# A change to a kernel

A Trainium2 kernel in Tile. Each change is traced through the code before it is run; then its result is given, and at the end why.

## The inputs

From the reference program:

~~~python
D_MODEL = 1024
BATCH = 1
SEQ = 2048
DEPTH = 1
DEC_BATCH = 8
DEC_SEQ = 8
PAST_LEN = 4096
PAGE_SIZE = 128
D_MIX = D_MODEL
HD_A = 64
H_A = (D_MIX // 2) // HD_A
D_A = H_A * HD_A
H_B = 4
DV_B = (D_MIX - D_A) // H_B
DK_B = DV_B // 2
D_B = H_B * DV_B
GATE_RANK = 16
GATE_TAU = 16.0
GLA_CHUNK = 64
DILATED = ((128, 1), (512, 4), (2048, 16))
MAX_WINDOW = 2048
BAND_BLOCK = 128
ROPE_THETA = 10000.0
EPS = 1e-6
SPLIT_SIZES = (D_A, D_A, D_A, H_B * DK_B, H_B * DK_B, D_B, GATE_RANK, D_A, D_B)
D_IN = sum(SPLIT_SIZES)
kernel_name = 'hymba_dilated_swa_gla_step'
_drawn_inputs = setup_inputs
def setup_inputs(seed: int = 0) -> dict:
    key = jax.random.key(seed)
    ks = jax.random.split(key, 13)
    win = min(MAX_WINDOW, PAST_LEN)
    nrm = lambda kk, shape, scale: scale * jax.random.normal(kk, shape, dtype=jnp.float32)
    return {
        'x_prompt': nrm(ks[0], (BATCH, SEQ, D_MODEL), 1.0),
        'x_sample': nrm(ks[1], (DEC_BATCH, DEC_SEQ, D_MODEL), 1.0),
        'cache_k_win': nrm(ks[2], (DEPTH, DEC_BATCH, win, H_A, HD_A), 1.0),
        'cache_v_win': nrm(ks[3], (DEPTH, DEC_BATCH, win, H_A, HD_A), 1.0),
        'state_gla': nrm(ks[4], (DEPTH, DEC_BATCH, H_B, DK_B, DV_B), 1.0),
        'norm_w': 1.0 + nrm(ks[5], (DEPTH, D_MODEL), 0.02),
        'w_in': nrm(ks[6], (DEPTH, D_MODEL, D_IN), D_MODEL ** -0.5),
        'w_gate_up': nrm(ks[7], (DEPTH, GATE_RANK, H_B * DK_B), GATE_RANK ** -0.5),
        'b_gate': nrm(ks[8], (DEPTH, H_B * DK_B), 0.1),
        'q_norm_w': 1.0 + nrm(ks[9], (DEPTH, HD_A), 0.02),
        'k_norm_w': 1.0 + nrm(ks[10], (DEPTH, HD_A), 0.02),
        'gla_norm_w': 1.0 + nrm(ks[11], (DEPTH, DV_B), 0.02),
        'w_out': nrm(ks[12], (DEPTH, D_MIX, D_MODEL), D_MIX ** -0.5),
    }
def setup_inputs(seed=0):
    import zlib
    import numpy as np
    out = dict(_drawn_inputs(seed))
    spreads = {}
    factors = {'q_norm_w': 62.511, 'gla_norm_w': 18.548}
    for name, (base, spread) in spreads.items():
        noise = np.random.default_rng([zlib.crc32(name.encode()), seed]).standard_normal(out[name].shape)
        drawn = base * np.exp(spread * noise) if base else spread * noise
        out[name] = __import__('jax').numpy.asarray(drawn.astype(out[name].dtype))
    for name, factor in factors.items():
        out[name] = (out[name] * factor).astype(out[name].dtype)
    return out
~~~

## The kernel

This version passes the check below. Parts that the changes do not touch are left out, as marked.

~~~python
from contextlib import ExitStack
import concourse.bass as bass
import concourse.tile as tile
from concourse import mybir
from concourse._compat import with_exitstack
F32 = mybir.dt.float32
F32R = mybir.dt.float32r
F16 = mybir.dt.float16
BF16 = mybir.dt.bfloat16
I32 = mybir.dt.int32
AF = mybir.ActivationFunctionType
ALU = mybir.AluOpType
AX = mybir.AxisListType
PSUM = bass.MemoryType.PSUM
DRAM = bass.MemoryType.DRAM
P = 128
# ... lines 17 to 22 left out
NS = 64
# ... lines 24 to 33 left out
BLOCKS = {
# ... lines 35 to 39 left out
    "vb": (2048, 512),
# ... lines 41 to 43 left out
def tile_hymba(ctx: ExitStack, tc: tile.TileContext, A: dict):
    nc = tc.nc
    PE, ACT, DVE, POOL, SP = nc.tensor, nc.scalar, nc.vector, nc.gpsimd, nc.sync
# ... lines 47 to 69 left out
    x_p = A["x_prompt"].rearrange("b s d -> (b s) d")
    x_s = A["x_sample"].rearrange("b s d -> (b s) d")
    w_in = A["w_in"][0]
    w_out = A["w_out"][0]
    y_p = A["y_prompt"].rearrange("b s d -> (b s) d")
    y_s = A["y_sample"].rearrange("b s d -> (b s) d")
    kw_p = A["k_win_prompt"].rearrange("l b s h d -> (l b s) (h d)")
    vw_p = A["v_win_prompt"].rearrange("l b s h d -> (l b s) (h d)")
    kn_s = A["k_new_sample"].rearrange("l b s h d -> (l b s) (h d)")
    vn_s = A["v_new_sample"].rearrange("l b s h d -> (l b s) (h d)")
# ... lines 80 to 84 left out
    ident = const("ident", [P, P], A["c_ident"])
    nw = const("nw", [P, KT], A["norm_w"][0].rearrange("(k p) -> p k", p=P))
# ... lines 87 to 95 left out
    def rsqrt(pool, out, ss, scale, n, w, tag, factor=1.0, eng=None):
# ... lines 97 to 99 left out
        (eng or DVE).tensor_scalar(v[:n], ss, scale, EPS, ALU.mult, ALU.add)
# ... lines 101 to 104 left out
        if w == 1:
            DVE.tensor_scalar(a[:n], r[:n], r[:n], half, ALU.mult, ALU.mult)
            DVE.tensor_scalar(a[:n], a[:n], v[:n], 1.5, ALU.mult, ALU.add)
            DVE.tensor_scalar(out, a[:n], r[:n], None, ALU.mult)
            return
        if eng is not None:
            eng.tensor_tensor(a[:n], r[:n], r[:n], ALU.mult)
            eng.tensor_tensor(a[:n], a[:n], v[:n], ALU.mult)
            eng.tensor_scalar(a[:n], a[:n], half, 1.5, ALU.mult, ALU.add)
# ... lines 114 to 117 left out
        DVE.scalar_tensor_tensor(out, a[:n], 1.5, r[:n], ALU.add, ALU.mult)
    class gla_core:
# ... lines 120 to 134 left out
        def turn(self):
# ... lines 136 to 138 left out
            POOL.tensor_tensor(prod[:C], zqk[:C, :, 0:256], zqk[:C, :, 256:512], ALU.mult)
            dd = gt.tile([P, nch * 4], F32, name=f"dd_{tagp}", tag="dd")
            DVE.tensor_reduce(
                dd[:C], prod[:C].rearrange("p c (h d) -> p (c h) d", d=64), AX.X, ALU.add
            )
            keep, two = self.keep
            Ac = self.Ac = keep.tile(
                [P, nch * 4, 64], F32, name=f"Ac_{tagp}", tag="A", bufs=two
            )
            POOL.tensor_tensor(
                Ac[:C],
                ident64[:C].unsqueeze(1).to_broadcast([C, nch * 4, 64]),
                dd[:C].unsqueeze(2).to_broadcast([C, nch * 4, 64]),
# ... lines 152 to 156 left out
            POOL.memset(gT[:], 1.0)
            pg = ps_p.tile([P, 512], F32, name=f"pg_{tagp}", tag="PT")
            for c in range(nch):
                PE.transpose(pg[:16, c * C : (c + 1) * C], zg[:C, c, :], ident[:C, :C])
            ACT.activation(gT[:16, :], pg[:16, :n], AF.Copy)
            for c in range(nch):
                pt = ps_p.tile([P, 512], F32, name=f"ptg_{tagp}_{c}", tag="PT")
                for i in range(4):
                    PE.transpose(
# ... lines 166 to 173 left out
        def decay(self):
# ... lines 175 to 177 left out
            for p in range(2):
                PE.matmul(
# ... lines 180 to 190 left out
            for p in range(2):
                DVE.tensor_tensor_scan(
                    b[:, p, :], self.scan_m[:, :n], la[:, p, :], 0.0, ALU.mult, ALU.add
# ... lines 194 to 196 left out
        def front(self, li):
# ... lines 198 to 203 left out
            dec = POOL.tensor_tensor(
                dv, bv, bv[:, :, 0:1, B - 1 : B].to_broadcast([P, M, 2, B]), ALU.subtract
# ... lines 206 to 208 left out
            for i, (rows, half) in enumerate(
                ((slice(0, P), 0), (slice(0, 64), 1), (slice(64, P), 1))
# ... lines 211 to 219 left out
            que = DVE.tensor_tensor(
                qbd[:, :, :n].rearrange("p i (m B) -> p i m B", B=B),
                qv[:, :, 1, :].unsqueeze(1).to_broadcast([P, 2, M, B]), ev[:, 1:3], ALU.mult,
            )
            st["pins"] = (dec.ins, que.ins)
        def back(self, li):
# ... lines 226 to 229 left out
            if B == 64:
                for c in range(nch):
                    for p in range(2):
                        PE.matmul(
# ... lines 234 to 242 left out
            for c in range(nch):
                for p in range(2):
                    o = (c * 2 + p) * 64
                    for k0 in range(0, C, 64):
                        PE.matmul(
# ... lines 248 to 252 left out
            DVE.copy_predicated(
                Ac[:C].rearrange("p g (m two B) -> p g m two B", two=2, B=B)[:, :, :, 1, :],
                self.mask[:C, li].bitcast(I32).unsqueeze(1)
                .to_broadcast([C, nch * 4, 32]).rearrange("p g (m B) -> p g m B", B=B),
                sc[:C, : nch * 128].rearrange("p (g m B) -> p g m B", g=nch * 4, B=B),
            )
        def queries(self):
            qe = self.qe = self.keep[0].tile(
                [P, 2, self.n], F32, name=f"qe_{self.tagp}", tag="qe", bufs=1
            )
            POOL.tensor_tensor(qe[:], self.qT, self.eb[:], ALU.mult)
# ... lines 264 to 268 left out
        def decayed(self, seg):
# ... lines 270 to 273 left out
            POOL.tensor_tensor(
                kd[:].rearrange("p a c -> p (a c)").rearrange("p (m s) -> p m s", s=seg),
                bv[:, :, seg - 1 : seg].to_broadcast([P, m, seg]), bv, ALU.subtract,
            )
            ACT.activation(kd[:], kd[:], AF.Exp, scale=1.0 / 16.0)
            POOL.tensor_tensor(kd[:], kd[:], self.kT, ALU.mult)
        def turned(self):
            gt, ps_t, C, nch, kd = self.keep[0], self.pools[2], self.C, self.nch, self.kd
            pt = ps_t.tile([P, 512], F32, name=f"ptk_{self.tagp}", tag="O")
            for c in range(nch):
                for p in range(2):
                    o = (c * 2 + p) * P
                    PE.transpose(pt[:C, o : o + P], kd[:, p, c * C : (c + 1) * C], ident[:])
            kdt = self.kdt = gt.tile([P, nch, 256], F32, name=f"kdt_{self.tagp}", tag="kdt", bufs=1)
            DVE.tensor_copy(kdt[:C].rearrange("p c f -> p (c f)"), pt[:C, : nch * 256])
    def gla_out(gt, O, n, row0, tagp, ss):
        ob = gt.tile([P, 512], F32, name=f"ob_{tagp}", tag="ob", bufs=2)
        ACT.activation(ob[:n], O[:n], AF.Copy)
# ... lines 292 to 315 left out
        while any(any(q is p for p in parts) for q in until):
# ... lines 317 to 324 left out
    ck, cv = (A[n_][0].rearrange("b w h d -> b w (h d)") for n_ in ("cache_k_win", "cache_v_win"))
    W = S
    with ExitStack() as c1:
        ps_Y, ps_S, ps_P, ps_O = (
            c1.enter_context(tc.tile_pool(name=f"ps_{n}", bufs=2, space=PSUM)) for n in "YSPO"
# ... lines 330 to 334 left out
        def right(stack, name, bufs):
            return stack.enter_context(
                tc.tile_pool(name=name, bufs=bufs, side="right", reuse_waits="tile")
# ... lines 338 to 357 left out
        def split(out, in_, f):
# ... lines 359 to 363 left out
            else:
                ACT.activation(f, in_, AF.Copy, scale=P_SCALE)
                ACT.activation(h, f, AF.Copy)
                POOL.tensor_tensor(l, f, h, ALU.subtract)
        def attend(tag, nh, nb, scores, mask, vf, nmf, denf, OT, pre=None, post=None, neg=-1.0):
            w = nb * P
            t = {}
            def qk():
                s_ps = ps_S.tile([P, 512], F32, name=f"s_{tag}", tag="S")
                s = t["s"] = sp.tile([P, 512], F32, name=f"p_{tag}", tag="s")
                for i in range(nh):
                    prods = scores(i)
                    for n, (q, k) in enumerate(prods):
                        PE.matmul(
# ... lines 378 to 382 left out
                for i in range(nh):
                    sl = slice(i * w, (i + 1) * w)
                    DVE.tensor_tensor_reduce(
                        s[:, sl], s_ps[:, sl], mask, neg, BIG, ALU.add, ALU.min, nmf(i)
# ... lines 387 to 390 left out
            def tr():
                p_ps = ps_P.tile([P, 512], F32, name=f"t_{tag}", tag="PT")
                for i in range(nh * nb):
                    PE.transpose(
# ... lines 395 to 399 left out
                w_ = slice(0, nh * w)
                split([pt[:, c, w_] for c in range(2)], p_ps[:, w_], t["s"][:, w_])
                yield
            def pv():
                for i in range(nh):
                    o_ = OT(i)
                    for n in range(2 * nb):
                        b, c = divmod(n, 2)
                        PE.matmul(
# ... lines 409 to 416 left out
        def added(out, O):
            o4 = O.rearrange("p (h c d) -> p h c d", c=2, d=HD)
# ... lines 419 to 421 left out
            DVE.tensor_tensor(out, o4[:, :, 0], l[:], ALU.add)
# ... lines 423 to 438 left out
        def prep(t):
# ... lines 440 to 472 left out
            for half in range(2):
                pt = ps_P.tile([P, 512], F32, name=f"ptx_{u}_{half}", tag="PT")
                for i in range(4):
                    k = 4 * half + i
                    PE.transpose(
# ... lines 478 to 494 left out
        def spread_max(v, tag):
            pt = ps_P.tile([P, 512], F32, name=f"mx_{tag}", tag="PT")
            PE.transpose(pt[:1, 0:P], v, ident[:])
            m = sm.tile([1, 1], F32, name=f"mm_{tag}", tag="mm")
            DVE.tensor_reduce(m[:], pt[:1, 0:P], AX.X, ALU.max)
            PE.matmul(
                pt[:, P : P + 1], ident[:1, :1].to_broadcast([1, P]), m[:], start=True, stop=True
# ... lines 502 to 573 left out
        def qk_take(nm_, i, g, z, inv, n, t, row0):
            if i == 0:
# ... lines 576 to 578 left out
                SP.dma_start(cs[:n], A["c_rope"][row0 : row0 + n])
                heads[t] = zs, ss, cs
            zs, ss, cs = heads[t]
            sq = zp.tile([P, 512], F32, name=f"sq_{nm_}_{t}", tag="z1")
            ACT.activation(sq[:n], z, AF.Square, scale=inv[:n])
            ACT.activation(zs[:n, i], z, AF.Copy, scale=inv[:n])
            DVE.tensor_reduce(
                ss[:n, i * NH : (i + 1) * NH], sq[:n].rearrange("p (h d) -> p h d", h=NH),
                AX.X, ALU.add,
            )
            return i == g - 1
        def qk_post(names, n, t):
# ... lines 591 to 594 left out
            rsqrt(sm, rs[:n, : g * NH], ss[:n, : g * NH], 1.0 / HD, n, g * NH, tag, eng=POOL)
            i0 = "qk".index(names[0])
            ct = sm.tile([P, 2, 2, 64], F32, name=f"ct_{tag}", tag="ct", bufs=1)
            POOL.tensor_tensor(
                ct[:n, :, :g], cs[:n].unsqueeze(2).to_broadcast([n, 2, g, 64]),
# ... lines 600 to 605 left out
            POOL.tensor_tensor(
                t1[:n, :g].rearrange("p g (h d) -> p g h d", h=NH),
                zs[:n, :g].rearrange("p g (h d) -> p g h d", h=NH),
                ct[:n, 0, :g].unsqueeze(2).to_broadcast([n, g, NH, 64]), ALU.mult,
            )
            for i in range(2):
                POOL.tensor_tensor(
                    t24[:, :, :, i, :], z4[:, :, :, 1 - i, :],
                    ct[:n, 1, :g, 32 * i : 32 * i + 32].unsqueeze(2).to_broadcast([n, g, NH, 32]),
                    ALU.mult,
                )
            DVE.tensor_tensor(t1[:n, :g], t1[:n, :g], t2[:n, :g], ALU.add)
            DVE.tensor_tensor(
                t2[:n, :g].rearrange("p g (h d) -> p (g h) d", h=NH),
                t1[:n, :g].rearrange("p g (h d) -> p (g h) d", h=NH),
                rs[:n, : g * NH].unsqueeze(2).to_broadcast([n, g * NH, 64]), ALU.mult,
# ... lines 622 to 624 left out
        def post(name, z, inv, n, t):
            done.add((name, t))
            row0 = S if t == "s" else t * P
            rows = slice(row0, row0 + n)
# ... lines 629 to 637 left out
            elif name == "g1":
# ... lines 639 to 645 left out
            elif name == "vb":
# ... lines 647 to 687 left out
        def sample_sum(acc, w, hs, c0, ncol):
            prods = [(part, k) for k in range(KT) for part in range(2)]
            for i, (part, k) in enumerate(prods):
                PE.matmul(
# ... lines 692 to 696 left out
            DVE.tensor_tensor(a[:, :ncol], a[:, :ncol], acc[:NS, :ncol], ALU.add)
# ... lines 698 to 714 left out
        def unit(m, pp, br, x):
            oc = slice(pp * 264, (pp + 1) * 264)
# ... lines 717 to 725 left out
            T = {}
# ... lines 727 to 748 left out
            def OT(i):
                if "O" not in T:
                    T["O"] = ps_O.tile([P, 512], F32, name=f"O_{br}_{m}_{pp}_{x}", tag="O")
                return T["O"][:, i * P : i * P + P]
            def post():
                added(T["o"][:, :, 0:64], T["O"][:])
# ... lines 755 to 757 left out
            for a in range(2):
                def scores(i, a=a):
                    k = kk[:, 4 * pp + 2 * a + i]
                    if br == 2:
                        k = k[:, x] if nb == 2 else k[:, x, m % 2]
                        qs = slice(x, 512, 4)
                    else:
# ... lines 765 to 767 left out
                        qs = slice(P * x, P * x + P)
# ... lines 769 to 786 left out
        def branch3(r):
            T = T3[r]
# ... lines 789 to 801 left out
            def OT(a, i):
                if ("O", a) not in T:
                    T["O", a] = ps_O.tile([P, 512], F32, name=f"O3_{r}_{a}", tag="O")
                return T["O", a][:, i * P : i * P + P]
            def post(a):
                o = T["o", a]
                added(o[:, :, 0:64], T["O", a][:])
# ... lines 809 to 829 left out
        def dot(out, kt, qt, tag):
            sk = sk_state["pool"]
            pr = sk.tile([P, 512], F32, name=f"pr_{tag}", tag="pr", bufs=1)
            POOL.tensor_tensor(pr[:], kt, qt, ALU.mult)
            sum_of(out, pr)
        def sum_of(out, pr):
            DVE.tensor_reduce(
                out, pr[:].rearrange("p (u k d) -> p u k d", u=2, k=4), AX.X, ALU.add
# ... lines 838 to 840 left out
        def sample_keys(b, t):
            sk = sk_state["pool"]
            qt = sk_state["q", t] = sk.tile([P, 512], F32, name=f"qb_{b}_{t}", tag="qbc")
            SP.dma_start(qt[:], q_s[8 * b + t : 8 * b + t + 1, :].to_broadcast([P, 512]))
# ... lines 845 to 871 left out
        for n_ in gmax:
            POOL.memset(gmax[n_][:], 0.28)
# ... lines 874 to 880 left out
        for k in range(4, KT):
            SP.dma_start(nwo[:, k : k + 1], A["gla_norm_w"][0].rearrange("(k p) -> p k", p=P))
        m3w = at1.tile([P, 384], F32, name="m3w")
        SP.dma_start(m3w[:], A["c_m3"])
        m3c = at1.tile([P, 384], F32, name="m3c")
        POOL.tensor_scalar(
# ... lines 887 to 894 left out
        for nm_, src in (("q", A["q_norm_w"]), ("k", A["k_norm_w"])):
            i = "qk".index(nm_)
            w = tabs[:, 0, i]
            SP.dma_start(w, src.to_broadcast([P, 64]))
            for half in range(2):
                SP.dma_start(
                    tabs[:, 1, i, 32 * half : 32 * half + 32],
                    src[:, 32 - 32 * half : 64 - 32 * half].to_broadcast([P, 32]),
# ... lines 903 to 946 left out
        def project(name, tiles):
            w, inv = loaded[name]
            _, ncol = BLOCKS[name]
            halves = [(name, 0, ncol)] if name != "g" else [("g0", 0, 272), ("g1", 272, 256)]
            for t in tiles:
# ... lines 952 to 954 left out
                for part, o0, nc_ in halves:
# ... lines 956 to 959 left out
                    else:
                        hi, lo = hT[t]
                        z = acc[:, :nc_]
                        cols = slice(o0, o0 + nc_)
                        for k in range(KT):
                            for i, (a_, p_) in enumerate(((hi, 0), (hi, 1), (lo, 0))):
                                PE.matmul(
# ... lines 967 to 1042 left out
        weave(host, att, [chain(load_w("g"), load_w("vb")), 4 * KT], [dots(), len(side) + 3])
# ... lines 1044 to 1047 left out
        gst, gl, gt, gc = (
            c_gla.enter_context(tc.tile_pool(name=n_, bufs=b_, reuse_waits="tile"))
            for n_, b_ in (("gst", 1), ("gl", 2), ("gt", 1), ("gc", 1))
        )
        gpools = (gl, gt, ps_O, ps_S, ps_P)
# ... lines 1053 to 1055 left out
        def gla_tables():
            SP.dma_start(wgu[:16, :], A["w_gate_up"][0])
            SP.dma_start(wgu[16:17, :], A["b_gate"])
            SP.dma_start(scan_m[:], A["c_scan"])
            for r0 in (0, 64):
                SP.dma_start(
                    masks[r0 : r0 + 64], A["c_gmask"][r0 : r0 + 64, :, r0 // 2 : r0 // 2 + 32]
# ... lines 1063 to 1065 left out
        for lst, nm_, shape, m, eng in (
            (st["E"], "E", [P, 3, 256], 2, DVE), (st["ks"], "ks", [P, 512], 3, DVE),
            (st["qbd"], "qbd", [P, 2, 256], 3, DVE), (Sbd, "Sbd", [P, 2, 256], 2, POOL),
# ... lines 1069 to 1074 left out
        POOL.memset(full[:], 0.0)
        mixed = set()
        ob_ss = kp.tile([P, 4 * (NT + 1)], F32, name="ob_ss")
        POOL.memset(ob_ss[:], 1.0)
# ... lines 1079 to 1081 left out
        def chunk(core, gc):
            c, r0 = gc % 2, gc * P
            ebv = core.eb[:].rearrange("p a (c s) -> p a c s", s=P)
            vb = vbs.pop(gc)
            old, new = Sbd[gc % 2], Sbd[(gc + 1) % 2]
            U = ps_O.tile([P, 512], F32, name=f"U_{gc}", tag="O")
            for h in range(4):
                p, j = divmod(h, 2)
                PE.matmul(
                    U[64 * j : 64 * j + 64, p * P : (p + 1) * P],
                    core.kdt[:, c, 64 * h : 64 * h + 64], vb[:, h * P : (h + 1) * P],
                    start=True, stop=True,
                )
            O = ps_O.tile([P, 512], F32, name=f"O_{gc}", tag="O")
            for p in range(2):
                if gc:
                    PE.matmul(
                        O[:, p * 256 : (p + 1) * 256], core.qe[:, p, c * P : (c + 1) * P],
                        old[:, p, :], start=True, stop=False,
                    )
                for j in range(2):
                    h = 2 * p + j
                    PE.matmul(
                        O[:, h * P : (h + 1) * P], full[:, c * 4 + h, :],
                        vb[:, h * P : (h + 1) * P], start=(gc == 0), stop=(gc == 0 or j == 1),
                    )
            for p in range(2):
                for j in range(2):
                    sl = slice(64 * j, 64 * j + 64)
                    DVE.scalar_tensor_tensor(
                        new[sl, p, j * P : (j + 1) * P], old[sl, p, j * P : (j + 1) * P],
                        ebv[sl, p, c, P - 1 : P],
                        U[sl, p * P : (p + 1) * P], ALU.mult, ALU.add,
                    )
            gla_out(gt, O, P, r0, f"c{gc}", at_heads(gc))
            mixed.add(gc)
        vbs = {}
        def fetch_vb(gc):
            vb = vbs[gc] = gl.tile([P, 512], F32, name=f"vb_{gc}", tag="vb")
            SP.dma_start(vb[:], vb_d[gc * P : (gc + 1) * P, :])
        def upto(name, t):
            while (name, t) not in done:
                yield WAIT
        def gla_prompt():
            NE, NL = S // 256, len(LEVELS)
            cores = [
                gla_core(gpools, st, 256 * e, 256, P, LEVELS, scan_m, masks, f"e{e}", full)
                for e in range(NE)
            ]
            cores[0].load()
            yield from upto("g0", 1)
            cores[0].load_gates()
            gla_tables()
            yield
            cores[0].turn()
            yield
            cores[0].decay()
            yield
            for e in range(NE + 1):
                core = cores[e] if e < NE else None
                last = cores[e - 1] if e else None
                nxt = cores[e + 1] if e + 1 < NE else None
                for s in range(NL + 2):
                    if core and s < NL:
                        core.front(s)
                    if last and s == 0:
                        last.turned()
                        for c in range(2):
                            yield from upto("vb", 2 * e - 2 + c)
                            fetch_vb(2 * e - 2 + c)
                    if core and s >= 2:
                        core.back(s - 2)
                    if last and s in (1, 2):
                        chunk(last, 2 * e - 3 + s)
                    if not core:
                        if s == 2:
                            return
                        yield
                        continue
                    if s == 3 and nxt:
                        yield from upto("g0", 2 * e + 3)
                        nxt.load()
                        nxt.load_gates()
                    if s == 5 and nxt:
                        nxt.turn()
                    if s == 6 and nxt:
                        nxt.decay()
                    if s == 7:
                        core.queries()
                        core.decayed(P)
                    if s == 8:
                        core.filled()
                    yield
        def sample_gla():
            while "dots" not in mixed:
                yield WAIT
            c_sg = ExitStack()
            g1 = c_sg.enter_context(tc.tile_pool(name="sg1", bufs=1, reuse_waits="tile"))
            scn = g1.tile([P, NS], F32, name="scan_s")
            SP.dma_start(scn[:], A["c_scan_s"])
            bm = g1.tile([NS, 8], F32, name="bm")
            SP.dma_start(bm[:], A["c_bm"])
            yield from upto("g0", "s")
            yield from upto("vb", "s")
            vb = g1.tile([NS, 512], F32, name="vb_s")
            SP.dma_start(vb[:], vb_d[S : S + NS, :])
            own = g1.tile([P, 512], F32, name="own", tag="vx")
            DVE.memset(own[:], 0.0)
            E, ks, qbd = (
                own[:, 0:192].rearrange("p (i c) -> p i c", i=3), own[:, 192:320],
                own[:, 320:448].rearrange("p (i c) -> p i c", i=2),
            )
            own = {"wgu": wgu, "E": [E] * 2, "ks": [ks] * 3, "qbd": [qbd] * 3}
            core = gla_core(
                gpools, own, S, NS, NS, LEVELS[:3], scn, masks, "smp", keep=(g1, 1)
# ... lines 1197 to 1202 stand in the diff
            yield
            for li in range(3):
                core.front(li)
                yield
                core.back(li)
            core.queries()
            core.decayed(8)
# ... lines 1210 to 1216 stand in the diff
                qxs = g1.tile([P, 8, 72], F32, name=f"qxs_{p}", tag="qxs")
                POOL.memset(qxs[:], 0.0)
# ... lines 1219 to 1244 stand in the diff
                SP.dma_start(ob_d[S : S + NS, p * 256 : (p + 1) * 256], ob[:])
                for j in range(2):
                    h = 2 * p + j
                    jk = gt.tile([P, P], BF16, name=f"obq_s{h}", tag="obq", bufs=2)
                    ACT.activation(
                        jk[:NS], ob[:, j * P : (j + 1) * P], AF.Square,
# ... lines 1251 to 1262 stand in the diff
                            vb[:, h * P : (h + 1) * P].unsqueeze(1).to_broadcast([NS, 4, P]),
# ... lines 1264 to 1282 stand in the diff
        def late_dots():
            for _ in range(6):
                yield
            scs = []
            sk_state["pool"] = c_sk.enter_context(
                tc.tile_pool(name="sk3", bufs=2, reuse_waits="tile")
            )
            todo = [(b, t) for b in range(6, 8) for t in (0, 4, 1, 5, 2, 6, 3, 7)]
            prods, sums = [], []
            for i in range(len(todo) + 2):
                while "pins" not in st:
                    yield WAIT
                with ExitStack() as order:
                    for p_ in st["pins"]:
                        order.enter_context(tc.issue_after(p_))
                    for out, pr in sums:
                        sum_of(out, pr)
                    if i > 1 and todo[i - 2][1] == 7:
                        keep_scores(todo[i - 2][0], scs.pop(0))
                    if i < len(todo):
                        sample_keys(*todo[i])
                    sums = []
                    if 0 < i <= len(todo):
                        b, t = todo[i - 1]
                        if t == 0:
                            scs.append(sk_state["pool"].tile(
                                [P, 2, 64], F32, name=f"sck_{b}", tag="sc"
                            ))
                        out = scs[-1][:].rearrange("p g (u t k) -> p g t u k", u=2, t=8)[:, :, t]
                        for g, k_ in ((1, sk_state["k3", t]), (0, sk_state["k2", t % 4])):
                            pr = sk_state["pool"].tile(
                                [P, 512], F32, name=f"pr{g}_{b}_{t}", tag="pr", bufs=4
                            )
                            POOL.tensor_tensor(pr[:], k_[:], sk_state["q", t][:], ALU.mult)
                            sums.append((out[:, g], pr))
                yield
            c_sk.close()
            mixed.add("dots")
        def beginning():
            for _ in range(15):
                yield
        gla_all = [chain(beginning(), gla_prompt()), 74]
        late = [late_dots(), 25]
        host = [rest("g", "vb"), steps("g") + steps("vb")]
        fetch = [load_w("gb"), 2 * KT + 1]
        left = weave(host, gla_all, fetch, late, until=[host, fetch])
        late = [[late[0], 2] for g, n in left if g is late[0]]
        late.append([sample_gla(), 32])
        gla_all = [gla_all[0], 32]
        host = [rest("gb"), steps("gb")]
        fetch = [chain(load_w("o0"), load_w("o1")), 4 * KT + 2]
        left = weave(host, gla_all, fetch, *late, until=[gla_all, *late])
        assert len(left) == 2
        host, fetch = left
        fin = Sbd[NT % 2]
        for h in range(4):
            p, j = divmod(h, 2)
            SP.dma_start(
                A["state_gla_prompt"][0, 0, h], fin[64 * j : 64 * j + 64, p, j * P : (j + 1) * P]
            )
        c_gla.close()
        cb = c1.enter_context(tc.tile_pool(name="cb", bufs=2, reuse_waits="tile"))
        cb1 = c1.enter_context(tc.tile_pool(name="cb1", bufs=1, reuse_waits="tile"))
        place = lambda t: slice(0, 1) if t == "s" else slice(t + 1, t + 2)
        p2, smx, smxa = (cb1.tile([P, NT + 1], F32, name=n_) for n_ in ("p2", "smx", "smxa"))
        va = cb1.tile([P, 2], F32, name="va")
        for i, c_ in enumerate((2048.0 / M_SCALE, 1.0 / (P_SCALE * W_SCALE * H_SCALE * V_SCALE))):
            DVE.tensor_scalar(va[:, i : i + 1], powers["v"][:], c_, None, ALU.mult)
        ob_rs = cb1.tile([P, 4 * (NT + 1)], F32, name="ob_rs")
        rsqrt(cb1, ob_rs[:], ob_ss[:], 1.0 / 128.0, P, 4 * (NT + 1), "ob")
        def scales(c):
            DVE.tensor_scalar(p2[:, c], gmax["a"][:, c], va[:, 0:1], None, ALU.mult)
            DVE.tensor_scalar(
                p2[:, c], gmax["b"][:, c], 11.4 / M_SCALE, p2[:, c], ALU.mult, ALU.max
            )
            power(p2[:, c], p2[:, c])
            DVE.reciprocal(smx[:, c], p2[:, c])
            DVE.tensor_scalar(smxa[:, c], smx[:, c], va[:, 1:2], None, ALU.mult)
        def gates(t, n, rows):
            pool, tag = (cb1, "zs") if t == "s" else (cb, "z")
# ... lines 1363 to 1377 left out
        def normed(t, n, rows):
# ... lines 1379 to 1382 left out
            for h in range(4):
                s = slice(h * P, (h + 1) * P)
# ... lines 1385 to 1393 left out
        def turned(tag, mt):
            mhl = cb.tile([P, 2, KT, P], F16, name=f"mh_{tag}", tag="mh")
            for a in range(2):
                pt = ps_S.tile([P, KT, P], F16, name=f"tm_{tag}_{a}", tag="S")
                for k in range(KT):
                    PE.transpose(pt[:, k, :], mt[:, a, k * P : (k + 1) * P], ident16[:])
                ACT.activation(mhl[:, a], pt[:], AF.Copy)
            return mhl[:, 0], mhl[:, 1]
        def sample_parts(mix):
            n = NS
            mh = cb.tile([P, KT, P], F16, name="mh_s", tag="mh")
            for half in (1, 0):
                pt = ps_P.tile([P, 512], F32, name=f"mt_s_{half}", tag="PT")
                for i in range(4):
                    k = 4 * half + i
                    PE.transpose(
# ... lines 1410 to 1416 left out
        def finish(tag, n, mixed_parts, xsrc, ydst):
# ... lines 1418 to 1425 left out
            for nh in range(2):
                cs = slice(512 * nh, 512 * nh + 512)
# ... lines 1428 to 1436 left out
                for i, (k, a_, part) in enumerate(prods):
                    PE.matmul(
# ... lines 1439 to 1443 left out
                for r0 in range(0, P, n):
                    DVE.scalar_tensor_tensor(
                        x[:n, cs], Y[r0 : r0 + n], inv[:n], x[:n, cs], ALU.mult, ALU.add
# ... lines 1447 to 1449 left out
        def combine(t):
            rows = slice(t * P, (t + 1) * P)
# ... lines 1452 to 1463 left out
            DVE.tensor_tensor(
                w[:], nm, mn[:].unsqueeze(1).to_broadcast([P, 3, NH]), ALU.subtract
# ... lines 1466 to 1468 left out
            DVE.tensor_reduce(mn[:], dw[:].rearrange("p g h -> p h g"), AX.X, ALU.add)
            DVE.reciprocal(mn[:], mn[:])
            DVE.scalar_tensor_tensor(
                w[:], w[:], smxa[:, place(t)], mn[:].unsqueeze(1).to_broadcast([P, 3, NH]),
# ... lines 1473 to 1476 left out
            for g, eng in ((0, DVE), (1, POOL), (2, POOL)):
                t_ = cb1.tile([P, NH, HD], F32, name=f"tc_{t}_{g}", tag=f"t{g}")
                eng.tensor_tensor(
                    t_[:], oc[:, g, :, 0:64],
                    w[:, g].unsqueeze(2).to_broadcast([P, NH, HD]), ALU.mult,
                )
                ts_.append(t_)
            DVE.tensor_tensor(ts_[0][:], ts_[0][:], ts_[1][:], ALU.add)
            POOL.tensor_tensor(ts_[0][:], ts_[0][:], ts_[2][:], ALU.add)
# ... lines 1486 to 1511 left out
        def prompt_out():
            for t in range(NT):
                rows = slice(t * P, (t + 1) * P)
                if t == NT // 2:
                    at_s = slice(S, S + NS)
# ... lines 1517 to 1537 left out
        SP.dma_start(hm[:], A["c_hm"])
        P3x = ss1.tile([P, 4, 8, 36], F32, name="P3x")
        POOL.memset(P3x[:], 0.0)
        P2x = ss1.tile([P, 4, 4, 36], F32, name="P2x")
        POOL.memset(P2x[:], 0.0)
        qx = ss1.tile([P, 4, 8, 32], F32, name="qx")
        POOL.memset(qx[:], 0.0)
# ... lines 1545 to 1548 left out
        def sample_new():
            for nm_, src in (("q", q_d), ("k", k_d)):
# ... lines 1551 to 1553 left out
                for p in range(4):
                    PE.transpose(
# ... lines 1556 to 1561 left out
                else:
                    qv = qx[:].rearrange("p a b (t k) -> p a (b t) k", k=4)
                    for j in range(2):
                        js = slice(64 * j, 64 * j + 64)
                        for i in range(2):
                            DVE.tensor_copy(qv[js, i::2, :, 2 * i + j], ptv[js, i::2])
        def sample_pair(bp):
# ... lines 1569 to 1572 left out
            R = ps_O.tile([P, 512], F32, name=f"R_{bp}", tag="O")
            Scg = ss1.tile([P, 4, 2, 32], F32, name=f"Scg_{bp}", tag="Scg")
            POOL.tensor_copy(
# ... lines 1576 to 1578 left out
            for g in range(2):
                PE.transpose(
# ... lines 1581 to 1583 left out
            def scores(out, keys):
                for i in range(2):
                    for u, bb in QUADS:
                        PE.matmul(
# ... lines 1588 to 1594 left out
            for bb in range(2):
# ... lines 1596 to 1599 left out
                for p in range(4):
                    PE.transpose(
# ... lines 1602 to 1609 left out
            SP.dma_start(sm_[:], A["c_smask"][bp])
            mc = ss1.tile([P, 64], F32, name=f"mc_{bp}", tag="smc")
            SP.dma_start(mc[:], A["c_smult"][bp])
            pr = ss1.tile([P, 448], F32, name=f"spr_{bp}", tag="spr")
            sml = ss1.tile([P, 4], F32, name=f"sml_{bp}", tag="sml")
            DVE.tensor_tensor_reduce(
                pr[:], R[:, :448], sm_[:], -1.0, BIG, ALU.add, ALU.min, sml[:, 0:1]
# ... lines 1617 to 1622 left out
            DVE.tensor_tensor_reduce(
                pr[:, 384:], pr[:, 384:], mc[:], 1.0, 0.0, ALU.mult, ALU.add, sml[:, 2:3]
            )
            DVE.tensor_tensor(sml[:, 3:4], sml[:, 1:2], sml[:, 2:3], ALU.add)
            DVE.reciprocal(sml[:, 3:4], sml[:, 3:4])
            yield
            T = ps_P.tile([P, 512], F32, name=f"T_{bp}", tag="PT")
            for g in range(3):
                PE.transpose(T[:, g * P : (g + 1) * P], pr[:, g * P : (g + 1) * P], ident[:])
            PE.transpose(T[:NS, 384:512], pr[:, 384:448], ident[:])
# ... lines 1633 to 1647 left out
            OS = ps_O.tile([P, 512], F32, name=f"OS_{bp}", tag="O")
            def values(ps, vs_, i):
                for x, (u, bb) in enumerate(QUADS):
                    PE.matmul(
# ... lines 1652 to 1681 left out
            DVE.tensor_tensor(
                t_[:].rearrange("p (h d) -> p h d", h=4),
                OS[:, 0:256].rearrange("p (h d) -> p h d", h=4),
                hm[:].unsqueeze(2).to_broadcast([P, 4, HD]), ALU.mult,
            )
            oo = ss1.tile([P, HD], F32, name=f"soo_{bp}", tag="soo")
            DVE.tensor_reduce(oo[:], t_[:].rearrange("p (h d) -> p d h", h=4), AX.X, ALU.add)
# ... lines 1689 to 1695 left out
        def sample_attention():
# ... lines 1697 to 1699 left out
            mixed.add("attended")
        weave(out, [sample_attention(), 4 * 16])
_INS = [
    "x_prompt", "x_sample", "cache_k_win", "cache_v_win", "state_gla", "norm_w", "w_in",
# ... lines 1704 to 1741 left out
    row = np.arange(128)
# ... lines 1743 to 1753 left out
        same = (2 * bp + bb)[:, None] == kb[None, :]
# ... lines 1755 to 1783 left out
~~~

## The check

Each version is built for the chip and then run in the instruction-level simulator with its race detector on. The run must end, and the outputs must be finite and agree with the reference within bounds. A version can fail by a data race, a semaphore race, a deadlock, NaN or inf, wrong values, a read of memory that it has not written, or a refusal by the build. The simulator fills memory that was never written with NaN and refuses most reads of bytes that still belong to an earlier tile. Tile gives a tile its slot at its first write; tiles of one tag take their slots in the order in which the code first writes them, while other ready work may be reordered; a deadlock over slots is found when the kernel is built.

## Change 1, to the kernel above

~~~diff
--- before.py
+++ after.py
@@ -1197,6 +1197,13 @@
             )
             core.load()
             core.load_gates()
+            s0 = A["state_gla"][0]
+            S0 = [g1.tile([P, 8, P], F32, name=f"S0_{p}") for p in range(2)]
+            for h in range(4):
+                SP.dma_start(
+                    S0[h // 2][64 * (h % 2) : 64 * (h % 2) + 64],
+                    s0[:, h].rearrange("b k v -> k b v"),
+                )
             core.turn()
             yield
             core.decay()
@@ -1210,7 +1217,6 @@
             core.turned()
             yield
             qe, eb, kdt, Am = core.qe, core.eb, core.kdt, core.Ac
-            s0 = A["state_gla"][0]
             so = A["state_gla_sample"][0]
             ebv = eb[:].rearrange("p a (b t) -> p a b t", t=8)
             for p in range(2):
@@ -1219,26 +1225,19 @@
                 POOL.tensor_copy(
                     qxs[:, :, 0:8], qe[:, p, :].rearrange("p (b t) -> p b t", t=8)
                 )
-                S0 = g1.tile([P, 8, 256], F32, name=f"S0_{p}", tag="S0")
-                POOL.memset(S0[:], 0.0)
-                for j in range(2):
-                    SP.dma_start(
-                        S0[64 * j : 64 * j + 64, :, j * P : (j + 1) * P],
-                        s0[:, 2 * p + j].rearrange("b k v -> k b v"),
-                    )
                 yield
                 qxp = qxs[:].rearrange("p b s -> p (b s)")
                 O = ps_O.tile([P, 512], F32, name=f"O_s{p}", tag="O")
-                for bt in range(8):
-                    PE.matmul(
-                        O[:NS, 0:256], qxp[:, 64 * bt : 64 * bt + 64],
-                        S0[:, bt, :], start=(bt == 0), stop=False,
-                    )
                 for j in range(2):
-                    h = 2 * p + j
+                    h, js = 2 * p + j, slice(64 * j, 64 * j + 64)
+                    for bt in range(8):
+                        PE.matmul(
+                            O[:NS, j * P : (j + 1) * P], qxp[js, 64 * bt : 64 * bt + 64],
+                            S0[p][js, bt, :], start=(bt == 0), stop=False,
+                        )
                     PE.matmul(
                         O[:NS, j * P : (j + 1) * P], Am[:NS, h, :],
-                        vb[:, h * P : (h + 1) * P], start=False, stop=(j == 1),
+                        vb[:, h * P : (h + 1) * P], start=False, stop=True,
                     )
                 ob = g1.tile([NS, 256], F32, name=f"ob_s{p}", tag="ob")
                 ACT.activation(ob[:], O[:NS, 0:256], AF.Copy)
@@ -1251,12 +1250,12 @@
                         accum_out=at_heads("s")[:NS, h : h + 1],
                     )
                 yield
-                for j in range(2):
-                    h = 2 * p + j
-                    js = slice(64 * j, 64 * j + 64)
-                    sd = S0[js, :, j * P : (j + 1) * P]
-                    for q in range(2):
-                        sq = sd[:, 4 * q : 4 * q + 4, :]
+            for p in range(2):
+                for q in range(2):
+                    sq = S0[p][:, 4 * q : 4 * q + 4, :]
+                    U = ps_O.tile([P, 512], F32, name=f"U_s{p}{q}", tag="O")
+                    for j in range(2):
+                        h = 2 * p + j
                         vx = g1.tile([NS, 4, P], F32, name=f"vx_{h}_{q}", tag="vx")
                         POOL.tensor_tensor(
                             vx[:],
@@ -1264,19 +1263,26 @@
                             bm[:, 4 * q : 4 * q + 4].unsqueeze(2).to_broadcast([NS, 4, P]),
                             ALU.mult,
                         )
-                        POOL.tensor_tensor(
-                            sq, sq,
-                            ebv[js, p, 4 * q : 4 * q + 4, 7:8].to_broadcast([64, 4, P]), ALU.mult
+                        PE.matmul(
+                            U[64 * j : 64 * j + 64], kdt[:NS, 0, 64 * h : 64 * h + 64], vx[:],
+                            start=True, stop=True,
                         )
-                        U = ps_O.tile([P, 512], F32, name=f"U_s{h}{q}", tag="O")
-                        PE.matmul(
-                            U[js], kdt[:NS, 0, 64 * h : 64 * h + 64], vx[:], start=True, stop=True
-                        )
-                        DVE.tensor_tensor(
-                            sq, sq, U[js].rearrange("p (b v) -> p b v", b=4), ALU.add
-                        )
-                        yield
-                    SP.dma_start(so[:, h].rearrange("b k v -> k b v"), sd)
+                        if j == 0:
+                            POOL.tensor_tensor(
+                                sq, sq,
+                                ebv[:, p, 4 * q : 4 * q + 4, 7:8].to_broadcast([P, 4, P]),
+                                ALU.mult,
+                            )
+                            yield
+                    DVE.tensor_tensor(
+                        sq, sq, U[:].rearrange("p (b v) -> p b v", b=4), ALU.add
+                    )
+                    yield
+                for j in range(2):
+                    SP.dma_start(
+                        so[:, 2 * p + j].rearrange("b k v -> k b v"),
+                        S0[p][64 * j : 64 * j + 64],
+                    )
             c_sg.close()
             yield
         c_sk = ExitStack()
~~~

### Trace

1. The hunks, in order.
- Hunk 1 adds two tiles `S0_0`, `S0_1`, each `[P, 8, P]` fp32, in pool `g1` (`bufs=1`), with no `tag=`. Four SP DMAs load head h into `S0[h // 2]`, partitions `64*(h%2)` to +64.
- Hunk 2 moves the name `s0` up.
- Hunk 3 removes the `[P, 8, 256]` tile of tag "S0", its memset and its loads. The `O` matmuls become one accumulation group per j, with K=64 operands on partitions `js`, writing columns `j*P` of one `ps_O` tile.
- Hunk 4 moves the state update into a second `for p` loop. `U` is now one tile per (p, q), tag "O".
- Hunk 5 has two matmuls write the halves of `U`. The decay and the add cover 128 partitions, and the stores follow the q loop.

2. Tags and slots of `S0`. The line is `S0 = [g1.tile([P, 8, P], F32, name=f"S0_{p}") for p in range(2)]`. Both tiles must be live together. `S0[0]` is loaded first, `S0[1]` is loaded right after it, and `S0[0]` is last read by the store in the second loop at p=0. Do the two share one slot? A tile's default tag is its name, and the names are `S0_0` and `S0_1`. Each therefore has a slot of its own under `bufs=1`. If the tag came from the variable `S0` instead, the load of `S0[1]` would wait for the store of `S0[0]`. That store comes after the p=1 output matmuls, which hold `qxs` and an "O" slot. The explicit `name=` differs per tile, so no such wait follows from the printed line.

3. SBUF space. Before: 8×256×4 = 8192 bytes per partition, one slot. After: 2 × 8×128×4 = 8192 bytes. The total is unchanged.

4. Writers of `S0`. h=0 fills `S0[0][0:64]`, h=1 fills `S0[0][64:128]`, h=2 fills `S0[1][0:64]`, h=3 fills `S0[1][64:128]`. Each source `s0[:, h]` rearranged to `k b v` is [64, 8, 128], which matches the destination. Every byte is written, so the removed memset leaves no hole. The removed memset also took away a Pool write that the loads had waited on.

5. Values of `O`. `qxs` is [P, 8, 72], zeroed, with queries in columns 0:8 of each block. `qxp[js, 64*bt : 64*bt+64]` puts batch bt's queries at local columns 8·bt to 8·bt+8: for bt=0 at flat 0..8, for bt=3 at flat 216 = 192+24, for bt=7 at flat 504 = 448+56. The slice end of 512 lies inside 576. Partitions `js` hold head 2p+j in both `qxp` and `S0[p]`. The old block-diagonal product gave the same sums, with zeros in the off blocks.

6. Written-bits. For j=0, bt=0 has `start=True`, bt=1..7 accumulate, and the `Am` matmul closes the group on columns 0:128. For j=1, bt=0 has `start=True` again. That clears the bits of the whole bank on quadrants 0 and 1 but leaves the data. Does it spoil j=0? Group 0 gets no further matmul after `stop=True`, so its data stays, and `ACT.activation(ob[:], O[:NS, 0:256], AF.Copy)` reads both halves.

7. Row tiles into the bank of `O`. All writes go to `O[:NS, ...]`, one PSUM tile of 2 KiB per partition, so one bank, partitions 0 to 63. The operand start partitions, in PE order for p=0, are:
- j=0, bt=0..7: `qxp[0:64]` and `S0[0][0:64]`, K=64, row 0.
- j=0 closing: `Am[:NS, 0, :]` and `vb`, K=64, row 0.
- j=1, bt=0..7: `qxp[64:128]` and `S0[0][64:128]`, K=64, row 64.
- j=1 closing: `Am[:NS, 1, :]` and `vb`, K=64, row 0.

The Trainium skill, "TensorE: Matmul & The Clock Gate", states that the row of the tile position comes from where the operands start in SBUF. It also states that matmuls in distinct row groups run concurrently, a few nanoseconds apart. Matmuls start and end in program order, but that does not keep their spans apart.

8. Do two row tiles write this bank and quadrant at once? The closing matmul of j=0 (row 0, columns 0:128) is followed directly by j=1, bt=0 (row 64, columns 128:256). Then j=1, bt=7 (row 64) is followed directly by the `Am` matmul (row 0), on the same columns 128:256 and the same partitions. The Trainium skill, "PSUM — Partial Sum Buffer", states that different row tiles cannot access one bank at the same time and that software must synchronise them. It adds that two such writes into one bank and quadrant raise the collision error. Tile gives two TensorE instructions queue order only, with no semaphore. No `yield`, wait or other engine's access to `O` stands between these matmuls. In the old code the eight K=128 matmuls and the `Am` matmuls all started at partition 0, so no row-64 tile existed. The new pairs are unordered writes from different row tiles into one bank: a PSUM bank conflict, at p=0 and again at p=1.

9. `U`. Both matmuls take `kdt[:NS, 0, ...]` and `vx[:]`, starting at partition 0, so they share row tile 0. They write partitions 0:64 and 64:128, which are different quadrants and different column tiles. Each `start=True` clears only its own quadrants. N = 4×128 = 512 fp32 fills exactly one bank, and both halves are written before the add.

10. Slots in the second loop. `vx` has one slot: the j=1 product waits for the j=0 matmul, which waits only for a slot of "O". `U` takes its slot at the j=0 write and keeps it across one `yield`, during which `chunk` may want two "O" slots for its own `U` and `O`. With `bufs=2`, chunk's `U` takes the free slot and chunk's `O` waits. The release of chunk's `U` comes from `DVE.scalar_tensor_tensor` reading `old`, `ebv` and `U`, none of which needs `O`. The slot frees, so no cycle forms here.

11. Update operands. Pool's `sq *= ebv[:, p, 4q:4q+4, 7:8]` is SBUF only, and partition 64j+k carries head 2p+j in both tiles. The DVE add has one PSUM input and an SBUF output. The in-place write of `sq` comes after the PE reads of `S0[p]` and is tracked across engines. For p=1, q=1 it covers batches 4..7, and the stores send `S0[1][0:64]` to head 2 and `S0[1][64:128]` to head 3.

12. Weighing. Coverage, values, written-bits, space and slots close on printed lines. The row-tile pairs of step 8 occur in PE program order on every schedule, first at the start of group j=1 for p=0. The forecast is a failure by a PSUM bank conflict reported as a data race. A slot deadlock from a shared tag, step 2, ranks well below it.

Verdict before the run: it fails with a data race (chance of passing: 22 in 100).

### Result

The version failed with a data race.

~~~text
PsumBankConflict: PSUM bank conflict (core 0): PE WRITE(O_s0_13133) and the earlier PE WRITE(O_s0_13133) both use PSUM bank 6, partitions 0-31, and nothing orders them: the earlier instruction is PE instruction #11016 and engine PE is only synchronized with PE instructions through #11001. PSUM collision: two Tensor Engine matmuls from different row tiles (stationary operands at SBUF partitions 0 and 64, tiling mode 64x64) write the same PSUM bank quadrant (partitions 0-63 and 0-63) without ordering. The PE array runs different row tiles of one tiling mode concurrently; on trn2 this is NRT error 1004 (PSUM_COLLISION) at 4 or more fp32 columns per matmul and silently wrong sums at 1-2 columns.
Prior Instruction I-13142 :  PE Matmult out=[dt.float32@O_s0_13133_set:[[512, 64], [1, 128]]] in=[dt.float32@vb_s_12727_set:[[512, 64], [1, 128]], dt.float32@Ac_smp_12745_set:[[256, 64], [1, 64]]] start_tensor_calc=False stop_tensor_calc=True tile_size=(64, 64) tile_position=(0, 0) 
Current Instruction I-13143 :  PE Matmult out=[dt.float32@O_s0_13133_set+128:[[512, 64], [1, 128]]] in=[dt.float32@S0_0_12735_set+65536:[[1024, 64], [1, 128]], dt.float32@qxs_0_13069_set+36864:[[576, 64], [1, 64]]] start_tensor_calc=True stop_tensor_calc=False tile_size=(64, 64) tile_position=(64, 0) 
~~~

## Trying a fix

Step 8 found it: I-13142 is the closing `Am` matmul of j=0 at tile_position (0, 0), and I-13143 is j=1, bt=0 at (64, 0), writing `O_s0` in bank 6. Starting j=1 at partition 0 with zeroed head-0 queries mends both pairs, at either p.

~~~diff
--- before.py
+++ after.py
@@ -1230,5 +1230,7 @@
                 O = ps_O.tile([P, 512], F32, name=f"O_s{p}", tag="O")
                 for j in range(2):
-                    h, js = 2 * p + j, slice(64 * j, 64 * j + 64)
+                    h, js = 2 * p + j, slice(0, 64 * j + 64)
+                    if j:
+                        POOL.memset(qxs[0:64, :, 0:8], 0.0)
                     for bt in range(8):
                         PE.matmul(
~~~

Every matmul into `O` now starts at partition 0, so row 64 is gone. For j=1, K is 128: rows 0:64 multiply finite state by zero, and rows 64:128 give the head's sums. Tile orders the memset after the j=0 reads and before those of j=1. No tile or space is added. The remaining risks are the change from K=64 to K=128 in one bank, and a fault in the second loop that the stopped run never reached. Chance of passing: 85 in 100.

The patched version passed the check.

The patched version passed, so the race is gone and the results agree with the reference; it was not run on a chip. The patch cures the fault. It gives up K=64 for j=1 and makes PE wait for a Pool memset between the two groups. The cause's "zeroed head-0 queries" holds for p=0 only: at p=1 the zeroed queries are head 2's. The second loop, which the forecast left open, passed too.

## Why change 1 failed

The rule comes from the message and from the Trainium skill, "PSUM — Partial Sum Buffer": matmuls from different row tiles of one tiling mode may not write one PSUM bank quadrant without ordering. The old kernel was protected because every operand of the `O` matmuls started at partition 0.

A chip would be harmed: each matmul writes 128 fp32 columns, and the skill page gives error 1004 from 4 columns up.

The trace in hindsight. Steps 7 and 8 decided it, and both hold.

A statement in step 10 is false: that the j=0 matmul "waits only for a slot of "O"". It also waits for `kdt` and for Pool's write of `vx`, and the first such write needs the slot of `own`, which also has `tag="vx"`.

Step 2 rested on a guess about the builder, "A tile's default tag is its name". The result settles the doubt: the kernel was built and ran, so no slot deadlock arose from `S0` or from step 10's slots. The patched version keeps the `S0` line and the update loop, and its pass bears out the updates in steps 9 and 11. For j=1 it replaces the K=64 product of step 5 with a K=128 one.

To carry over. When a change replaces a zero-padded K=128 matmul by K=64 slices at partitions 0 and 64, list the operand start partition of every matmul that writes the PSUM tile, in PE order. Matmuls from different row tiles of one tiling mode that write the same bank and quadrant with nothing ordering them collide, even on disjoint columns.
